# A change to a kernel

A Trainium2 kernel in raw Bass. Each change is traced through the code before it is run; then its result is given, and at the end why.

## The inputs

From the reference program:

~~~python
D_MODEL = 1024
BATCH = 1
SEQ = 512
DEPTH = 1
N_META = 16
N_HEADS = 8
HEAD_DIM = 128
ATTN_WIDTH = N_HEADS * HEAD_DIM
N_IDX_HEADS = 8
IDX_DIM = 64
TOPK_MAX = 256
CONV_WIDTH = D_MODEL
CONV_K = 3
D_FF = ((8 * D_MODEL // 3 + 255) // 256) * 256
Q_BLOCK = 128
EPS = 1e-6
IDX_SCALE = (N_IDX_HEADS ** -0.5) * (IDX_DIM ** -0.5)
_PROJ_SIZES = [ATTN_WIDTH, ATTN_WIDTH, ATTN_WIDTH,
               N_IDX_HEADS * IDX_DIM, IDX_DIM, N_IDX_HEADS,
               CONV_WIDTH, CONV_WIDTH, CONV_WIDTH,
               D_MODEL, D_MODEL]
PROJ_WIDTH = int(sum(_PROJ_SIZES))
PROJ_SPLITS = [int(s) for s in np.cumsum(_PROJ_SIZES)[:-1]]
CHUNK = 64
MIX = D_MODEL
W_LRU = MIX // 2
LRU_BLOCKS = 8
LRU_BW = W_LRU // LRU_BLOCKS
LRU_C = 8.0
CONV_A = 4
SB_HEADS = 4
SB_DH = MIX // 4 // SB_HEADS
SB_W = SB_HEADS * SB_DH
DF_HEADS = 4
DF_DV = MIX // 4 // DF_HEADS
DF_DQK = DF_DV // 2
DF_W = DF_HEADS * DF_DV
D_FF_2 = ((8 * D_MODEL // 3 + 255) // 256) * 256
CONV_FF = 3
def setup_inputs(seed=0):
    out = dict(first_inputs(seed))
    for name, value in second_inputs(seed + 1).items():
        if name != "x":
            out[name + "_2"] = value
    return out
def setup_inputs(seed=0):
    import zlib
    import numpy as np
    out = dict(_drawn_inputs(seed))
    spreads = {}
    factors = {'norm_ffn_g': 3.501,
     'norm1_g_2': 3.212,
     'conv_a_b_2': 8.476,
     'b_rgate_2': 35.903,
     'b_igate_2': 33.338,
     'lam_k1_2': 8.0,
     'subln_g_2': 28.665,
     'norm2_g_2': 11.413,
     'conv_ff_b_2': 23.593,
     'final_g_2': 22.953}
    for name, (base, spread) in spreads.items():
        noise = np.random.default_rng([zlib.crc32(name.encode()), seed]).standard_normal(out[name].shape)
        drawn = base * np.exp(spread * noise) if base else spread * noise
        out[name] = __import__('jax').numpy.asarray(drawn.astype(out[name].dtype))
    for name, factor in factors.items():
        out[name] = (out[name] * factor).astype(out[name].dtype)
    return out
~~~

## The kernel

This version passes the check below. Parts that the changes do not touch are left out, as marked.

~~~python
from contextlib import ExitStack
import numpy as np
import concourse.bass as bass
from concourse import mybir
F32 = mybir.dt.float32
F32R = mybir.dt.float32r
I32 = mybir.dt.int32
ALU = mybir.AluOpType
ACT = mybir.ActivationFunctionType
AX = mybir.AxisListType
P = 128
D = 1024
KC = D // P
T = 512
META = 16
N = T + META
HALF = N // 2
BANK = 512
QB = T // P
HEADS = 8
IDX_HEADS, IDX_DIM = 8, 64
# ... lines 22 to 28 left out
FFC = FF // P
# ... lines 30 to 32 left out
LAM_INIT = 0.8 - 0.6 * float(np.exp(-0.3 * 0))
# ... lines 34 to 45 left out
FIRST, COUNT, OWNER, LETGO = {}, {}, {}, {}
# ... lines 47 to 50 left out
    LETGO[_name] = dict(_n)
# ... lines 52 to 61 left out
DF_UNITS = [(n, b) for n in range(4) for b in range(QB)]
EXT = [META + P * (b + 1) for b in range(QB)]
# ... lines 64 to 67 left out
V_MIX, V_CW, V_FFN, V_FIN, V_N1, V_CAW, V_CAB, V_BR, V_BI, V_LAM, V_N2, V_FIN2, V_ROWS = 0, 8, 32, 40, 48, 56, 72, 76, 80, 84, 88, 96, 104
def two_blocks(nc, x, meta_tokens, norm_mix_g, w_in, w_attn_out, conv_w, w_conv_out, w_out, norm_ffn_g, w_gate,
# ... lines 70 to 72 left out
    with ExitStack() as ctx:
        def sem(name):
            return ctx.enter_context(nc.semaphore(name))
# ... lines 76 to 80 left out
        def place(reg, name, shape, dt=F32):
            nbytes = int(np.prod(shape[1:])) * 4
            t = nc.alloc_sbuf_tensor_at(name, shape, dt, offset=reg[0])
            reg[0] += (nbytes + 31) // 32 * 32
            assert reg[0] <= reg[1], (name, reg)
            return t
        def again(reg, start):
            return [start, reg[1]]
# ... lines 89 to 94 left out
        ident = solo("ident", [P, P])
        ones = solo("ones", [P, P])
        tri = solo("tri", [P, P])
        before = solo("before", [P, P])
        hide = solo("hide", [P, P])
        VEC = solo("VEC", [P, 3, P])
        eps_t = solo("eps_t", [P, 1])
        zero_t = solo("zero_t", [P, 1])
        GF1 = solo("GF1", [P, KC])
# ... lines 104 to 108 left out
        small = solo("small", [P, 128])
        DIST = solo("DIST", [P, T])
        GSUB = solo("GSUB", [P, 64])
        LAMV = solo("LAMV", [P, 4, 32])
        r_a = region(2 * 4 * KC * N)
        a0 = r_a[0]
        AH = place(r_a, "AH", [P, KC, N], F32R)
        AL = place(r_a, "AL", [P, KC, N], F32R)
# ... lines 117 to 129 left out
        XR = place(rb2, "XR", [P, QB, D])
        XM = place(rb2, "XM", [META, D])
        VR = place(rb2, "VR", [P, 3, P])
# ... lines 133 to 141 left out
        QT = place(r_q, "QT", [P, HEADS, T])
# ... lines 143 to 147 left out
        H0 = place(r_x, "H0", [P, KC, N])
# ... lines 149 to 161 left out
        rg2 = again(r_g, g0)
        QI = place(rg2, "QI", [P, 4, T])
        KI = place(rg2, "KI", [P, N])
        WIT = place(rg2, "WIT", [P, N])
        rg3 = again(r_g, g0)
# ... lines 167 to 170 left out
        S = place(r_s, "S", [P, QB, PADS + N])
        rs2 = again(r_s, s0)
        BIAS = place(rs2, "BIAS", [P, T])
        WR = place(rs2, "WR", [P, 2, 4, P])
        R = place(rs2, "R", [P, T])
        r_t = region(4 * (4 * T + QB * 256 + 2 * T + 4 * T))
        t0 = r_t[0]
        SQ = place(r_t, "SQ", [P, 2, N])
# ... lines 179 to 184 stand in the diff
        rt3 = again(r_t, t0)
        LT = place(rt3, "LT", [P, 2, N])
        CT = place(rt3, "CT", [P, 2, T])
        PT = place(rt3, "PT", [P, 2, 5 * P])
        QS = place(rt3, "QS", [P, 2, P])
        YS = place(rt3, "YS", [P, 2, P])
        rt4 = again(r_t, t0)
# ... lines 192 to 194 left out
        rt9 = again(r_t, t0)
# ... lines 196 to 198 left out
        US = place(again(r_t, rt4[0]), "US", [P, 4, T])
        SQT = place(rt4, "SQT", [P, 2, T])
        SS = place(rt4, "SS", [P, T])
        ROOT = place(rt4, "ROOT", [P, T])
        rt5 = again(r_t, t0)
        XC = place(rt5, "XC", [P, 4, T])
        OC = place(rt5, "OC", [P, QB, 256])
        L = place(rt5, "L", [P, 2, 2, T])
        rt6 = again(r_t, rt5[0])
        A2 = place(again(r_t, rt5[0]), "A2", [P, 2, T])
        OSQ = place(rt5, "OSQ", [P, QB, 256])
        VT2 = place(rt6, "VT2", [P, 2, T])
        rt8 = again(r_t, t0)
        DISTI = place(rt8, "DISTI", [P, T], I32)
# ... lines 213 to 223 stand in the diff
        h_scratch = nc.dram_tensor("h_scratch", (P, KC, T), F32).ap()
        raw_loaded = [sem(f"raw_loaded{i}") for i in range(RAW_SLOTS)]
        w_hi = sem("w_hi")
        w_ready = sem("w_ready")
        pool_seen = sem("pool_seen")
        dve_seen, act_seen = sem("dve_seen"), sem("act_seen")
        panel_done = sem("panel_done")
# ... lines 231 to 237 stand in the diff
        sq_ready = {n: sem(f"sq_ready_{n}") for n in NORMS}
        ms_added = {n: sem(f"ms_added_{n}") for n in NORMS}
        rt_ready = {n: sem(f"rt_ready_{n}") for n in NORMS}
        rstd_ready = {n: sem(f"rstd_ready_{n}") for n in NORMS}
        normed = {n: sem(f"normed_{n}") for n in NORMS}
        LATE = ["ffn", "n1", "n2", "fin2"]
        ss_added = {n: sem(f"ss_added_{n}") for n in LATE}
# ... lines 245 to 247 left out
        a_hi, a_lo = sem("a_hi"), sem("a_lo")
        b_hi, b_lo = sem("b_hi"), sem("b_lo")
        h_stored, h_loaded = sem("h_stored"), sem("h_loaded")
        ki_ready, ki_twin = sem("ki_ready"), sem("ki_twin")
        wq_done, wq_ready = sem("wq_done"), sem("wq_ready")
        idx_done, relu_done, score_step = sem("idx_done"), sem("relu_done"), sem("score_step")
# ... lines 254 to 261 left out
        small_loaded, wr_cleared = sem("small_loaded"), sem("wr_cleared")
        act_step, dve_step = sem("act_step"), sem("dve_step")
        cl_ready, lam_e, lam_ready, gate_half = sem("cl_ready"), sem("lam_e"), sem("lam_ready"), sem("gate_half")
        lam_sum, cl_exp = sem("lam_sum"), sem("cl_exp")
# ... lines 266 to 277 left out
        block = ctx.enter_context(nc.Block())
        def pick(t, i):
            return t[:, bass.ds(i, 1)].rearrange("p o n -> p (o n)")
        def chunk_of(t, i):
            return t[:, bass.ds(i, 1), 0:T].rearrange("p o n -> p (o n)")
        def cols(ap, w):
            return ap.rearrange("p (a n) -> p a n", a=2) if w == N else ap
        A_USE, B_USE = {}, {}
        for _use, _pieces in ((A_USE, [("mix", KC), ("conv", KC), ("mixed", KC), ("act0", 8), ("act1", 8), ("act2", 6), ("n2", KC)]),
                              (B_USE, [("y", KC), ("ffn", KC), ("n1", KC), ("m2", 7), ("ff0", 8), ("ff1", 8), ("ff2", 6)])):
            _b = 0
            for _n_, _c in _pieces:
                _use[_n_] = _b
                _b += _c
        M2 = {piece: i + 1 for i, piece in enumerate(["lru", "sb0", "sb1", "df0", "df1", "sb2", "sb3"])}
# ... lines 293 to 300 stand in the diff
                k, b = src.shape[0] // P, src.shape[1] // P
                sp.dma_start(RAW[:, slot, 0:k * b].rearrange("p (k b) c -> p k (b c)", b=b),
                             src.rearrange("(k p) c -> p k c", p=P)).then_inc(raw_loaded[slot], 16)
            def run(first, blocks, src):
                with sp.Fori(0, blocks) as i:
                    for j in range(RAW_SLOTS):
                        load((first + j) % RAW_SLOTS, src(i, j), first - RAW_SLOTS + 1 + j + i * RAW_SLOTS)
            def columns(w, c0, width=P):
                return lambda i, j: w[:, bass.ds(i * (4 * width) + (c0 + j * width), width)]
# ... lines 310 to 328 left out
            for name, w in (("co", w_conv_out), ("ao", w_attn_out), ("wo", w_out)):
                run(FIRST[name], 2, columns(w[0], 0))
                if name == "co":
                    sp.wait_ge(h_stored, 16)
                    sp.wait_ge(a_lo, A_USE["conv"] + KC)
                    sp.dma_start(H[:], h_scratch).then_inc(h_loaded, 16)
# ... lines 335 to 351 left out
            for b in range(QB):
                sp.wait_ge(out_ready, b + 1)
                sp.dma_start(out[0, b * P:(b + 1) * P, :], OUT[:, b]).then_inc(stored, 16)
            sp.wait_ge(stored, 16 * QB)
        @block.gpsimd
        def _(pool):
            pool.memset(ident[:], 0.0).then_inc(const_step, 1)
            pool.memset(ones[:], 1.0).then_inc(const_step, 1)
            pool.memset(hide[:], 0.0).then_inc(const_step, 1)
            pool.memset(eps_t[:], EPS).then_inc(const_step, 1)
# ... lines 362 to 372 left out
            def split(slot, w, loaded, used, p):
# ... lines 374 to 379 left out
                nc.gpsimd.tensor_tensor(WL[:, w], RAW[:, slot], WH[:, w].bitcast(F32), ALU.subtract).then_inc(w_ready, 1)
# ... lines 381 to 388 left out
        def _(pe):
            mm = nc.tensor.matmul
            def slot_of(name, i):
                return (FIRST[name] + i) % 2
            def panel(name, i, at, rhs, ready, wide=False, rows=P, kc=KC, half=None, owner=None):
                s = slot_of(name, i)
                rh, rl = rhs
                if half in (None, 0):
                    pe.wait_ge(w_ready, at + (FIRST[name] + 1))
                    who = owner or OWNER[name]
                    if owner is None:
                        pe.wait_ge(freed[who], at + (LETGO[name][who] - 1))
                parts = [(WH, rh), (WH, rl), (WL, rh)]
                last = None
                ks = range(kc) if half is None else range(half * kc // 2, (half + 1) * kc // 2)
                for k in ks:
                    if ready is not None:
                        pe.wait_ge(ready[0], ready[1] + k + 1)
                    for n, (w, a) in enumerate(parts):
                        st, sp_ = k == 0 and n == 0, k == kc - 1 and n == 2
                        if wide:
                            for h in range(2):
                                last = mm(PJ[0:rows, s, h, 0:HALF], w[:, s, k, 0:rows], a[:, k, h * HALF:(h + 1) * HALF], start=st, stop=sp_)
                        else:
                            last = mm(PJ[0:rows, s, 0, 0:T], w[:, s, k, 0:rows], a[:, k, :], start=st, stop=sp_)
                if half in (None, 1):
                    last.then_inc(panel_done, 1)
            def enter(name):
                prev = ORDER[ORDER.index(name) - 1]
                if OWNER[prev] != OWNER[name]:
                    for who in ("act", "dve"):
                        pe.wait_ge(freed[who], LETGO[name][who])
            def stage(name, rhs, ready, lead=None, **kw):
                enter(name)
                first = 0
                if lead:
                    panel(name, 0, 0, rhs, ready, half=0, **kw)
                    lead()
                    panel(name, 0, 0, rhs, ready, half=1, **kw)
                    panel(name, 1, 1, rhs, ready, **kw)
                    first = 1
                with pe.Fori(0, COUNT[name] // 2 - first) as i:
                    for j in range(2):
                        panel(name, j, i * 2 + (2 * first + j), rhs, ready, **kw)
# ... lines 433 to 465 stand in the diff
            pe.wait_ge(freed["act"], LETGO["qi"]["act"])
# ... lines 467 to 488 stand in the diff
                for j in range(2):
                    pe.wait_ge(freed["act"], i * 2 + (LETGO["v"]["act"] + j + 1))
                    pe.wait_ge(v_ready, i * 2 + (j + 1))
                    for t in range(4):
                        nc.tensor.transpose(PX[:, 0, t * P:(t + 1) * P], VTT[:, j, t * P:(t + 1) * P], ident[:])
                    nc.tensor.transpose(PX[0:META, 1, 0:P], VTT[:, j, T:N], ident[:]).then_inc(v_turned, 1)
            stage("cu", a_wide, mix, wide=True)
            stage("cc", a_wide, mix, wide=True)
            enter("gates")
# ... lines 498 to 500 left out
            def qk(i, u):
# ... lines 502 to 505 left out
                last = mm(PX[:, 0, 0:min(EXT[b], BANK)], QS[:, u % 2], head[:, 0:min(EXT[b], BANK)], start=True, stop=True)
# ... lines 507 to 509 left out
            def turn_p(i, u):
# ... lines 511 to 515 left out
                nc.tensor.transpose(TAIL_P[0:META, 0:P], LT[:, u % 2, (b + 1) * P:EXT[b]], ident[:]).then_inc(p_turned, 1)
# ... lines 517 to 524 left out
            def turn_y(i, u):
                pe.wait_ge(ys_ready, i * NU + (u + 2))
                pe.wait_ge(y_ready, i * NU + (u + 1))
                nc.tensor.transpose(TURNED_Y[:, 0:P], YS[:, u % 2], ident[:]).then_inc(y_turned, 1)
# ... lines 529 to 705 left out
            pe.wait_ge(freed["dve"], LETGO["wo2b"]["dve"])
            with pe.Fori(0, COUNT["wo2b"] // 2) as i:
                for j in range(2):
                    slot = slot_of("wo2b", j)
                    pe.wait_ge(freed["dve"], i * 2 + (LETGO["wo2b"]["dve"] - 1 + j))
# ... lines 711 to 716 left out
            for b in range(QB):
                for k in range(KC):
                    pe.wait_ge(normed["fin2"], k + 1)
# ... lines 720 to 724 left out
        def _(act):
# ... lines 726 to 728 left out
            def rows(at, tile, src, n):
                act.dma_start(VR[at:at + n, tile, :], src).then_inc(vec_loaded, 16)
            def flat(v):
                return v.rearrange("o (c p) -> (o c) p", p=P)
            for at, v in ((V_MIX, norm_mix_g), (V_FFN, norm_ffn_g), (V_N1, norm1_g), (V_CAB, conv_a_b), (V_BR, b_rgate),
                          (V_BI, b_igate), (V_LAM, lru_lambda), (V_N2, norm2_g)):
                rows(at, 0, flat(v), v.shape[1] // P)
            for at, v in ((V_FIN, norm_final_g), (V_FIN2, final_g)):
                rows(at, 0, v.rearrange("(c p) -> c p", p=P), KC)
            rows(V_CW, 0, conv_w.rearrange("o j (c p) -> (o j c) p", p=P), 3 * KC)
            rows(V_CAW, 0, conv_a_w.rearrange("o j (c p) -> (o j c) p", p=P), 4 * 4)
            taps = conv_ff_w.rearrange("o j (c p) -> (o j c) p", p=P)
            rows(0, 1, taps[0:4 * FFC], 4 * FFC)
            rows(0, 2, taps[4 * FFC:6 * FFC], 2 * FFC)
            rows(2 * FFC, 2, flat(conv_ff_b), 2 * FFC)
# ... lines 744 to 777 stand in the diff
                act.wait_ge(panel_done, at + (FIRST[name] + 1))
            after("ki", 0)
            go(cols(KI[0:64, :], N), PJ[0:64, 0, :, 0:HALF], ACT.Copy).then_inc(ki_ready, 1)
            go(cols(WIT[64:72, :], N), PJ[64:72, 0, :, 0:HALF], ACT.Copy).then_inc(freed["act"], 1)
            act.wait_ge(ki_ready, 1)
            act.dma_start(KI[64:128, :], KI[0:64, :]).then_inc(ki_twin, 16)
            def copies(name, dst, wide=False):
                with act.Fori(0, COUNT[name] // 2) as i:
                    for j in range(2):
                        s = slot_of(name, j)
                        after(name, i * 2 + j)
                        if wide:
                            go(cols(dst(i * 2 + j), N), PJ[:, s, :, 0:HALF], ACT.Copy).then_inc(freed["act"], 1)
# ... lines 791 to 804 stand in the diff
                    after("v", i * 2 + j)
                    go(cols(VTT[:, j, :], N), PJ[:, slot_of("v", j), :, 0:HALF], ACT.Copy).then_inc(freed["act"], 1)
                for j in range(2):
# ... lines 808 to 813 stand in the diff
            act.wait_ge(h_stored, 16)
            with act.Fori(0, 4) as i:
                def stage_q(u):
                    j, b = units[u]
                    g = i * NU + u
                    if u >= 2:
                        act.wait_ge(qk_done, i * NU + (u - 1))
                    go(QS[:, u % 2], QT[:, bass.ds(i * 2 + j, 1), b * P:(b + 1) * P].rearrange("p o n -> p (o n)"),
                       ACT.Copy, scale=ATT_SCALE).then_inc(qs_ready, 1)
                stage_q(0)
                stage_q(1)
                for s in range(NU + 4):
                    j = s // 2
                    if s % 2 == 1 and j < 6 and j % 3 != 0:
                        act.wait_ge(panel_done, i * 6 + (FIRST["gates"] + j + 1))
                        go(pick(GA if j % 3 == 1 else GB, i * 2 + j // 3), PJ[:, slot_of("gates", j), 0, :],
                           ACT.Tanh, scale=0.5).then_inc(freed["act"], 1)
                    if 0 <= s - 3 < NU:
# ... lines 832 to 834 left out
                        go(QT[:, bass.ds(i * 2 + units[u][0], 1), units[u][1] * P:(units[u][1] + 1) * P].rearrange("p o n -> p (o n)"),
                           TURNED_Y[:, 0:P], ACT.Copy).then_inc(y_ready, 1)
                    if 0 <= s - 1 < NU:
# ... lines 838 to 841 left out
                        go(PT[0:META, u % 2, 4 * P:5 * P], TAIL_P[0:META, 0:P], ACT.Copy).then_inc(pt_ready, 1)
# ... lines 843 to 850 left out
            act.wait_ge(freed["dve"], LETGO["co"]["dve"])
            for k in range(KC):
                go(AH[:, k, 0:T], U[:, k, META:N], ACT.Copy).then_inc(a_hi, 1)
            act.wait_ge(y_ready, 1 + HEADS * QB)
            for k in range(KC):
                go(BH[:, k], QT[:, k], ACT.Copy).then_inc(b_hi, 1)
            act.wait_ge(wr_cleared, 1)
            for g, w in enumerate((w_rgate, w_igate)):
                for r in range(2):
                    act.dma_start(WR[64 * r:64 * r + 64, g, :, 64 * r:64 * r + 64],
                                  w[0].rearrange("(c r) i o -> r i c o", r=2)[r]).then_inc(small_loaded, 16)
            with act.Fori(0, 4) as i:
                for j in range(2):
                    act.wait_ge(mixed_ready, i * 2 + (j + 1))
                    go(AH[:, bass.ds(i * 2 + j, 1), 0:T].rearrange("p o n -> p (o n)"), pick(GB, i * 2 + j), ACT.Copy).then_inc(a_hi, 1)
            def feed(norm_name, stage_name, gain, dst, hi, per=1):
                with act.Fori(0, KC // 2) as i:
                    for j in range(2):
                        c = i * 2 + j
                        if per == 1:
                            act.wait_ge(freed["dve"], c + (LETGO[stage_name]["dve"] + 1))
                        elif j == 0:
                            act.wait_ge(freed["dve"], i + (LETGO[stage_name]["dve"] + 1))
                        if dst is not None:
                            act.sem_inc(act_seen, 1)
                            go(chunk_of(dst, c), pick(H, c), ACT.Identity, bias=zero_t[:], scale=VEC[:, 0, bass.ds(c + gain, 1)]).then_inc(hi, 1)
# ... lines 877 to 911 left out
            def df_step(u):
                if u < len(DF_UNITS):
                    E = (DF_UNITS[u][1] + 1) * P
# ... lines 915 to 923 left out
                if 1 <= u <= len(DF_UNITS):
                    E = (DF_UNITS[u - 1][1] + 1) * P
# ... lines 926 to 963 left out
            def sb_softplus(n):
                act.wait_ge(act_step, 2 * n + 1)
                go(LN[:], LN[:], ACT.Exp, scale=-1.0).then_inc(act_step, 1)
                act.wait_ge(act_step, 2 * n + 2)
                go(LN[:], LN[:], ACT.Ln, bias=ones[:, 0:1]).then_inc(sb_ln, 1)
# ... lines 969 to 975 left out
            go(small[:, 80:96], small[:, 64:80], ACT.Sqrt, bias=eps_t[:], scale=1.0 / 64).then_inc(oc_root, 1)
            sb_z(1)
            sb_softplus(1)
            for n in range(4):
                act.wait_ge(sb_sum, 3 * (n + 1))
                go(Z[:, n % 2], Z[:, n % 2], ACT.Exp).then_inc(sb_w, 1)
                sb_hi(n)
                if n == 1:
                    for c in range(2):
                        act.wait_ge(oc_turned, c + 1)
                        go(BH[:, 6 + c, :], SIDE[c], ACT.Copy).then_inc(b_hi, 1)
# ... lines 987 to 991 left out
            for g, (c0, n) in enumerate(GROUPS):
                name = f"gv{g}"
                with act.Fori(0, n // 2) as i:
                    for j in range(2):
                        q = i * 2 + j
                        for m in range(2):
                            act.wait_ge(freed["dve"], i * 4 + (LETGO[name]["dve"] + 2 * j + m + 1))
                            act.sem_inc(act_seen, 1)
                            go(T1[:, 2 * j + m], US[:, 2 * j + m], ACT.Identity,
                               bias=VEC[:, 2, bass.ds(q + (2 * FFC + FFC * m + c0), 1)],
                               scale=VEC[:, 2, bass.ds(q + (FFC * m + c0), 1)]).then_inc(conv_base, 1)
                            if m == 0:
                                act.wait_ge(taps_done, i * 4 + (2 * c0 + 2 * j + 1))
                                go(SG[:, j], T1[:, 2 * j], ACT.Tanh, scale=0.5).then_inc(tanh_ready, 1)
                        act.wait_ge(ff_step, q + (FFC + c0 + 1))
                        go(pick(BH, q), T2[:, j], ACT.Copy).then_inc(b_hi, 1)
            feed("fin2", "ed2", None, None, None)
            root("fin2")
            for b in range(QB):
                act.wait_ge(out_turned, b + 1)
                go(OUT[:, b], PJ[:, b % 2].rearrange("p a n -> p (a n)"), ACT.Copy).then_inc(out_ready, 1)
        @block.vector
        def _(dve):
            ts, tt, stt = nc.vector.tensor_scalar, nc.vector.tensor_tensor, nc.vector.scalar_tensor_tensor
            for e, credit in ((freed["dve"], CREDIT), (logits_ready, 1), (ys_ready, 1)):
                dve.sem_inc(e, credit)
            steps = [0]
            def step(ins):
                ins.then_inc(dve_step, 1)
                steps[0] += 1
            def settled():
                dve.wait_ge(dve_step, steps[0])
            dve.wait_ge(consts_ready, 5)
# ... lines 1025 to 1088 stand in the diff
                dve.wait_ge(panel_done, at + (FIRST[name] + 1))
            dve.wait_ge(wq_done, 1)
            ts(WQ[:].rearrange("p b h -> p (b h)"), PB6[:, 0:QB * IDX_HEADS], IDX_SCALE, None, ALU.mult).then_inc(wq_ready, 1)
            dve.wait_ge(wq_ready, 1)
            for b in range(QB):
                sc = S[:, b, PADS:PADS + EXT[b]]
                for h in range(IDX_HEADS):
                    n = b * IDX_HEADS + h
                    dve.wait_ge(relu_done, n + 1)
                    if h == 0:
                        ts(sc, RL[:, n % 2, 0:EXT[b]], WQ[:, b, h:h + 1], None, ALU.mult).then_inc(score_step, 1)
                    else:
                        dve.wait_ge(score_step, n)
                        stt(out=sc, in0=RL[:, n % 2, 0:EXT[b]], scalar=WQ[:, b, h:h + 1], in1=sc,
                            op0=ALU.mult, op1=ALU.add).then_inc(score_step, 1)
            dve.wait_ge(score_step, QB * IDX_HEADS)
            for b in range(QB):
                own = S[:, b, PADS + EXT[b] - P:PADS + EXT[b]]
                tt(own, own, hide[:], ALU.add).then_inc(topk_step, 1)
                nc.vector.memset(S[:, b, 0:PADS], SENTINEL).then_inc(topk_step, 1)
            for b in range(QB):
                base = 2 * QB + b * 2 * ROUNDS
                row = S[:, b, 0:PADS + EXT[b]]
# ... lines 1112 to 1116 left out
                    dve.sem_inc(dve_seen, 1)
                    nc.vector.match_replace(row, MX8[:], row, TAKEN).then_inc(topk_step, 1)
            dve.wait_ge(topk_step, 2 * QB * (1 + ROUNDS // 1))
            for b in range(QB):
                m = S[:, b, PADS:PADS + EXT[b]]
                ts(m, m, TAKEN / 1.5, HIDDEN, ALU.is_gt, ALU.mult).then_inc(mask_ready, 1)
            dve.wait_ge(mask_ready, QB)
# ... lines 1124 to 1129 stand in the diff
                    after("cc", i * 2 + j)
                    u = cols(pick(U, i * 2 + j), N)
                    tt(u, u, PJ[:, slot_of("cc", j), :, 0:HALF], ALU.mult).then_inc(freed["dve"], 1)
            dve.wait_ge(mask_ready, 2 * QB)
            dve.wait_ge(freed["dve"], LETGO["gates"]["dve"])
            units = [(j, b) for j in range(2) for b in range(QB)]
            NU = len(units)
            with dve.Fori(0, 4) as i:
                def conv(j):
                    c = i * 2 + j
                    def tap(t):
                        return VEC[:, 0, bass.ds(c + (V_CW + t * KC), 1)]
                    def seen(t):
                        return U[:, bass.ds(c, 1), META - 2 + t:N - 2 + t].rearrange("p o n -> p (o n)")
                    dve.wait_ge(freed["dve"], i * 2 + (LETGO["gates"]["dve"] - 1 + j))
                    ts(CT[:, j], seen(2), tap(2), None, ALU.mult).then_inc(conv_step, 1)
                    for t in (1, 0):
                        dve.wait_ge(conv_step, i * 6 + (3 * j + 2 - t))
                        stt(out=CT[:, j], in0=seen(t), scalar=tap(t), in1=CT[:, j], op0=ALU.mult, op1=ALU.add).then_inc(conv_step, 1)
                for s in range(NU + 2):
                    if s in (1, 7):
# ... lines 1151 to 1153 left out
                        tt(U[:, bass.ds(i * 2 + j, 1), META:N].rearrange("p o n -> p (o n)"), CT[:, j],
                           PJ[:, slot_of("gates", 3 * j), 0, :], ALU.mult).then_inc(freed["dve"], 1)
                    if 0 <= s - 1 < NU:
                        u = s - 1
                        dve.wait_ge(exp_done, i * NU + (u + 1))
                        nc.vector.reciprocal(RINV[:, u % 4:u % 4 + 1], RS[:, u % 2:u % 2 + 1]).then_inc(rinv_ready, 1)
                    if 0 <= s - 2 < NU:
# ... lines 1161 to 1163 left out
                        ts(YS[:, u % 2], PB7[:, 0:P], RINV[:, u % 4:u % 4 + 1], None, ALU.mult).then_inc(ys_ready, 1)
                    if s < NU:
                        b = units[s][1]
                        dve.wait_ge(qk_done, i * NU + (s + 1))
                        tt(LT[:, s % 2, 0:EXT[b]], PX_flat[:, 0:EXT[b]], S[:, b, PADS:PADS + EXT[b]], ALU.add).then_inc(logits_ready, 1)
                        dve.wait_ge(logits_ready, i * NU + (s + 2))
                        nc.vector.tensor_reduce(NMX[:, s % 2:s % 2 + 1], LT[:, s % 2, 0:EXT[b]], AX.X, ALU.max, negate=True).then_inc(max_ready, 1)
                    if s in (0, 5):
                        conv(s // 5)
            for k in range(KC):
                dve.wait_ge(a_hi, A_USE["conv"] + k + 1)
                tt(AL[:, k, 0:T], U[:, k, META:N], AH[:, k, 0:T].bitcast(F32), ALU.subtract).then_inc(a_lo, 1)
            for k in range(KC):
                dve.wait_ge(b_hi, B_USE["y"] + k + 1)
                tt(BL[:, k], QT[:, k], BH[:, k].bitcast(F32), ALU.subtract).then_inc(b_lo, 1)
# ... lines 1179 to 1181 left out
            with dve.Fori(0, 4) as i:
                for j in range(2):
                    after("co", i * 2 + j)
                    g = pick(GB, i * 2 + j)
                    stt(out=g, in0=g, scalar=1.0, in1=PJ[:, slot_of("co", j), 0, :], op0=ALU.add, op1=ALU.mult).then_inc(freed["dve"], 1)
            with dve.Fori(0, 4) as i:
                for j in range(2):
# ... lines 1189 to 1191 left out
                    stt(out=ga, in0=ga, scalar=1.0, in1=PJ[:, slot_of("ao", j), 0, :], op0=ALU.add, op1=ALU.mult).then_inc(freed["dve"], 1)
# ... lines 1193 to 1285 left out
            def df_step(u):
                if u < len(DF_UNITS):
                    n, b = DF_UNITS[u]
                    E = (b + 1) * P
# ... lines 1290 to 1301 left out
                if 1 <= u <= len(DF_UNITS):
                    v = u - 1
                    E = (DF_UNITS[v][1] + 1) * P
# ... lines 1305 to 1485 left out
~~~

## The check

Each version is built for the chip and then run in the instruction-level simulator with its race detector on. The run must end, and the outputs must be finite and agree with the reference within bounds. A version can fail by a data race, a semaphore race, a deadlock, NaN or inf, wrong values, a read of memory that it has not written, or a refusal by the build. The simulator fills memory that was never written with NaN and refuses most reads of bytes that still belong to an earlier tile.

## Change 1, to the kernel above

~~~diff
--- before.py
+++ after.py
@@ -179,6 +179,7 @@
         TN = place(r_t, "TN", [P, 2, N])
         RT = place(r_t, "RT", [P, N])
         RSTD = place(r_t, "RSTD", [P, N])
+        SSM = place(r_t, "SSM", [P, N])
         rt2 = again(r_t, t0)
         RL = place(rt2, "RL", [P, 2, N])
         VTT = place(rt2, "VTT", [P, 2, N])
@@ -213,11 +214,12 @@
         assert top[0] <= nc.sbuf_usable_end, top
         PJ = ctx.enter_context(nc.psum_tensor("PJ", [P, 2, 2, BANK], F32))
         PX = ctx.enter_context(nc.psum_tensor("PX", [P, 2, BANK], F32))
-        PB6 = ctx.enter_context(nc.psum_tensor("PB6", [P, BANK], F32))
-        PB7 = ctx.enter_context(nc.psum_tensor("PB7", [P, BANK], F32))
+        PB = ctx.enter_context(nc.psum_tensor("PB", [P, 2, BANK], F32))
+        PB6, PB7 = PB[:, 0, :], PB[:, 1, :]
+        INDEX_BANKS = [PX[:, :, :].rearrange("p a n -> p (a n)"), PB[:, :, :].rearrange("p a n -> p (a n)")]
         TURNED_Y, TAIL_P = PJ[:, 0, 1, :], PJ[:, 1, 1, :]
-        SB_Z = [PX[:, 0, :], PX[:, 1, :], PB6[:, :]]
-        SB_TAIL = [PB7[:, :], PJ[:, 0, 1, :], PJ[:, 1, 1, :]]
+        SB_Z = [PX[:, 0, :], PX[:, 1, :], PB6]
+        SB_TAIL = [PB7, PJ[:, 0, 1, :], PJ[:, 1, 1, :]]
         SB_OUT = PX[:, 0, :]
         SIDE = [PJ[:, 0, 1, :], PJ[:, 1, 1, :]]
         PX_flat = PX[:, :, :].rearrange("p a n -> p (a n)")
@@ -231,7 +233,8 @@
         freed = {"act": sem("freed_act"), "dve": sem("freed_dve")}
         consts_ready = sem("consts_ready")
         const_step = sem("const_step")
-        x_loaded, meta_loaded, vec_loaded = sem("x_loaded"), sem("meta_loaded"), sem("vec_loaded")
+        x_loaded = [sem(f"x_loaded{h}") for h in range(2)]
+        meta_loaded, vec_loaded, mix_summed = sem("meta_loaded"), sem("vec_loaded"), sem("mix_summed")
         xt_done, h0_ready = sem("xt_done"), sem("h0_ready")
         vec_done, vec_ready = sem("vec_done"), sem("vec_ready")
         NORMS = ["mix", "ffn", "fin", "n1", "n2", "fin2"]
@@ -293,8 +296,11 @@
         M2_PIECES = len(M2)
         @block.sync
         def _(sp):
-            sp.dma_start(XR[:], x[0].rearrange("(t p) d -> p t d", p=P)).then_inc(x_loaded, 16)
             sp.dma_start(XM[:], meta_tokens).then_inc(meta_loaded, 16)
+            for h in range(2):
+                half_d = slice(h * (D // 2), (h + 1) * (D // 2))
+                sp.dma_start(XR[:, :, half_d], x[0].rearrange("(t p) d -> p t d", p=P)[:, :, half_d]).then_inc(x_loaded[h], 16)
+            sp.wait_ge(x_loaded[0], 16)
             def load(slot, src, free):
                 if free is not None:
                     sp.wait_ge(w_ready, free)
@@ -433,33 +439,28 @@
             def late_sum(name):
                 pe.wait_ge(ss_added[name], KC + 2)
                 mm(PX[:, 0, 0:T], ones[:], SS[:], start=True, stop=True).then_inc(ss_summed[name], 1)
-            def norm(name, width):
-                for k in range(KC):
-                    pe.wait_ge(sq_ready[name], k + 1)
-                    if width == N:
-                        mm(PX[:, 0, 0:HALF], ones[:], SQ[:, k % 2, 0:HALF], start=k == 0, stop=k == KC - 1)
-                        last = mm(PX[:, 1, 0:HALF], ones[:], SQ[:, k % 2, HALF:N], start=k == 0, stop=k == KC - 1)
-                    else:
-                        last = mm(PX[:, 0, 0:T], ones[:], SQ[:, k % 2, 0:T], start=k == 0, stop=k == KC - 1)
-                    last.then_inc(ms_added[name], 1)
             a_wide = (AH[:, :, :], AL[:, :, :])
             a_x = (AH[:, :, META:N], AL[:, :, META:N])
             a_t = (AH[:, :, 0:T], AL[:, :, 0:T])
             b_t = (BH[:, :, :], BL[:, :, :])
             pe.wait_ge(consts_ready, 5)
-            pe.wait_ge(vec_loaded, 16 * 15)
-            for t, rows in enumerate((V_ROWS, 88, 88)):
-                last = nc.tensor.transpose(PB6[:, t * P:t * P + rows], VR[0:rows, t, :], ident[0:rows, 0:rows])
-            last.then_inc(vec_done, 1)
-            pe.wait_ge(x_loaded, 16)
             pe.wait_ge(meta_loaded, 16)
             for k in range(KC):
+                if k % (KC // 2) == 0:
+                    pe.wait_ge(x_loaded[k // (KC // 2)], 16)
                 if k >= 2:
                     pe.wait_ge(h0_ready, k - 1)
                 for t in range(QB):
                     nc.tensor.transpose(PJ[:, k % 2, 0, t * P:(t + 1) * P], XR[:, t, k * P:(k + 1) * P], ident[:])
                 nc.tensor.transpose(PJ[:, k % 2, 1, 0:META], XM[:, k * P:(k + 1) * P], ident[0:META, 0:META]).then_inc(xt_done, 1)
-            norm("mix", N)
+            pe.wait_ge(vec_loaded, 16 * 15)
+            for t, rows in enumerate((V_ROWS, 88, 88)):
+                last = nc.tensor.transpose(PB6[:, t * P:t * P + rows], VR[0:rows, t, :], ident[0:rows, 0:rows])
+            last.then_inc(vec_done, 1)
+            pe.wait_ge(ms_added["mix"], KC)
+            for h in range(2):
+                last = mm(PX[:, h, 0:HALF], ones[:], SSM[:, h * HALF:(h + 1) * HALF], start=True, stop=True)
+            last.then_inc(mix_summed, 1)
             mix = (a_lo, A_USE["mix"])
             panel("ki", 0, 0, a_wide, mix, wide=True, rows=IDX_DIM + IDX_HEADS)
             stage("qi", a_x, mix)
@@ -467,22 +468,29 @@
             for b in range(QB):
                 last = nc.tensor.transpose(PB6[:, b * 8:b * 8 + 8], WIT[64:72, META + b * P:META + (b + 1) * P], ident[64:72, 64:72])
             last.then_inc(wq_done, 1)
-            pe.wait_ge(freed["act"], LETGO["q"]["act"])
-            pe.wait_ge(ki_twin, 16)
-            for b in range(QB):
-                for h in range(IDX_HEADS):
-                    n, r = b * IDX_HEADS + h, 64 * (h % 2)
-                    if n >= 2:
-                        pe.wait_ge(relu_done, n - 1)
-                    dst = (PX_flat, PJ[:, 0].rearrange("p a n -> p (a n)"))[n % 2]
-                    lhs = QI[r:r + 64, h // 2, b * P:(b + 1) * P]
-                    last = mm(dst[:, 0:min(EXT[b], BANK)], lhs, KI[r:r + 64, 0:min(EXT[b], BANK)], start=True, stop=True)
-                    if EXT[b] > BANK:
-                        last = mm(dst[:, BANK:EXT[b]], lhs, KI[r:r + 64, BANK:EXT[b]], start=True, stop=True)
-                    last.then_inc(idx_done, 1)
+            def index_product(n):
+                b, h = n // IDX_HEADS, n % IDX_HEADS
+                r = 64 * (h % 2)
+                if n >= 2:
+                    pe.wait_ge(relu_done, n - 1)
+                dst = INDEX_BANKS[n % 2]
+                lhs = QI[r:r + 64, h // 2, b * P:(b + 1) * P]
+                last = mm(dst[:, 0:min(EXT[b], BANK)], lhs, KI[r:r + 64, 0:min(EXT[b], BANK)], start=True, stop=True)
+                if EXT[b] > BANK:
+                    last = mm(dst[:, BANK:EXT[b]], lhs, KI[r:r + 64, BANK:EXT[b]], start=True, stop=True)
+                last.then_inc(idx_done, 1)
+            enter("q")
+            per_half = QB * IDX_HEADS // (2 * COUNT["q"])
+            for h in range(2 * COUNT["q"]):
+                panel("q", h // 2, h // 2, a_x, mix, half=h % 2)
+                if h == 0:
+                    pe.wait_ge(freed["act"], LETGO["q"]["act"])
+                    pe.wait_ge(ki_twin, 16)
+                    pe.wait_ge(wq_ready, 1)
+                for n in range(h * per_half, (h + 1) * per_half):
+                    index_product(n)
+            stage("k", a_wide, mix, wide=True)
             pe.wait_ge(relu_done, QB * IDX_HEADS)
-            stage("q", a_x, mix)
-            stage("k", a_wide, mix, wide=True)
             with pe.Fori(0, 4) as i:
                 for j in range(2):
                     panel("v", j, i * 2 + j, a_wide, mix, wide=True)
@@ -744,34 +752,28 @@
             act.dma_start(GSUB[:], subln_g[0].partition_broadcast(P)).then_inc(small_loaded, 16)
             for n, v in enumerate((lam_q1, lam_k1, lam_q2, lam_k2)):
                 act.dma_start(LAMV[:, n, :], v[0].partition_broadcast(P)).then_inc(small_loaded, 16)
+            def square(k):
+                act.wait_ge(h0_ready, k + 1)
+                if k >= 2:
+                    act.wait_ge(ms_added["mix"], k - 1)
+                go(SQ[:, k % 2], H0[:, k], ACT.Square).then_inc(sq_ready["mix"], 1)
+            for k in range(KC):
+                act.wait_ge(xt_done, k + 1)
+                go(H0[:, k, META:N], PJ[:, k % 2, 0, :], ACT.Copy)
+                go(H0[:, k, 0:META], PJ[:, k % 2, 1, 0:META], ACT.Copy).then_inc(h0_ready, 1)
+                if k >= 1:
+                    square(k - 1)
+            square(KC - 1)
+            act.dma_start(h_scratch, H0[:, :, META:N]).then_inc(h_stored, 16)
             act.wait_ge(vec_done, 1)
             for t, n in enumerate((V_ROWS, 4 * FFC, 4 * FFC)):
                 last = go(VEC[:, t, 0:n], PB6[:, t * P:t * P + n], ACT.Copy)
             last.then_inc(vec_ready, 1)
-            act.wait_ge(cl_ready, 1)
-            go(small[:, 4:8], small[:, 0:4], ACT.Exp, scale=-1.0).then_inc(cl_exp, 1)
-            act.wait_ge(lam_sum, 1)
-            go(small[:, 42:44], small[:, 40:42], ACT.Exp).then_inc(lam_e, 1)
+            act.wait_ge(mix_summed, 1)
+            go(cols(RT[:], N), PX[:, :, 0:HALF], ACT.Sqrt, bias=eps_t[:], scale=1.0 / D).then_inc(rt_ready["mix"], 1)
             for k in range(KC):
-                act.wait_ge(xt_done, k + 1)
-                go(H0[:, k, META:N], PJ[:, k % 2, 0, :], ACT.Copy)
-                go(H0[:, k, 0:META], PJ[:, k % 2, 1, 0:META], ACT.Copy).then_inc(h0_ready, 1)
-            act.wait_ge(h0_ready, KC)
-            act.dma_start(h_scratch, H0[:, :, META:N]).then_inc(h_stored, 16)
-            def norm(name, src, width, src_ready, split, per=1):
-                for k in range(KC):
-                    act.wait_ge(src_ready[0], src_ready[1] + k // per + 1)
-                    if k >= 2:
-                        act.wait_ge(ms_added[name], k - 1)
-                    go(SQ[:, k % 2, 0:width], src[:, k, :], ACT.Square).then_inc(sq_ready[name], 1)
-                act.wait_ge(ms_added[name], KC)
-                ms = PX[:, :, 0:HALF] if width == N else PX[:, 0, 0:T]
-                go(cols(RT[:, 0:width], width), ms, ACT.Sqrt, bias=eps_t[:], scale=1.0 / D).then_inc(rt_ready[name], 1)
-                if split:
-                    for k in range(KC):
-                        act.wait_ge(normed[name], k + 1)
-                        go(AH[:, k, 0:width], TN[:, k % 2, 0:width], ACT.Copy).then_inc(a_hi, 1)
-            norm("mix", H0, N, (h0_ready, 0), True)
+                act.wait_ge(normed["mix"], k + 1)
+                go(AH[:, k], TN[:, k % 2], ACT.Copy).then_inc(a_hi, 1)
             def slot_of(name, i):
                 return (FIRST[name] + i) % 2
             def after(name, at):
@@ -791,14 +793,17 @@
                         else:
                             go(dst(i * 2 + j), PJ[:, s, 0, :], ACT.Copy).then_inc(freed["act"], 1)
             copies("qi", lambda c: pick(QI, c))
-            for n in range(QB * IDX_HEADS):
-                b = n // IDX_HEADS
-                act.wait_ge(idx_done, n + 1)
-                if n >= 2:
-                    act.wait_ge(score_step, n - 1)
-                src = (PX_flat, PJ[:, 0].rearrange("p a n -> p (a n)"))[n % 2]
-                go(RL[:, n % 2, 0:EXT[b]], src[:, 0:EXT[b]], ACT.Relu).then_inc(relu_done, 1)
-            copies("q", lambda c: pick(QT, c))
+            per_half = QB * IDX_HEADS // (2 * COUNT["q"])
+            for h in range(2 * COUNT["q"]):
+                for n in range(h * per_half, (h + 1) * per_half):
+                    E = EXT[n // IDX_HEADS]
+                    act.wait_ge(idx_done, n + 1)
+                    if n >= 2:
+                        act.wait_ge(score_step, n - 1)
+                    go(RL[:, n % 2, 0:E], INDEX_BANKS[n % 2][:, 0:E], ACT.Relu).then_inc(relu_done, 1)
+                if h % 2 == 1:
+                    after("q", h // 2)
+                    go(QT[:, h // 2], PJ[:, slot_of("q", h // 2), 0, :], ACT.Copy).then_inc(freed["act"], 1)
             copies("k", lambda c: pick(KT, c), wide=True)
             with act.Fori(0, 4) as i:
                 for j in range(2):
@@ -808,6 +813,10 @@
                     act.wait_ge(v_turned, i * 2 + (j + 1))
                     go(V[:, 0:4, bass.ds((i * 2 + j) * P, P)], PX[:, 0, :].rearrange("p (t d) -> p t d", t=4), ACT.Copy)
                     go(V[0:META, 4, bass.ds((i * 2 + j) * P, P)], PX[0:META, 1, 0:P], ACT.Copy).then_inc(v_ready, 1)
+            act.wait_ge(cl_ready, 1)
+            go(small[:, 4:8], small[:, 0:4], ACT.Exp, scale=-1.0).then_inc(cl_exp, 1)
+            act.wait_ge(lam_sum, 1)
+            go(small[:, 42:44], small[:, 40:42], ACT.Exp).then_inc(lam_e, 1)
             copies("cu", lambda c: pick(U, c), wide=True)
             units = [(j, b) for j in range(2) for b in range(QB)]
             NU = len(units)
@@ -1025,64 +1034,26 @@
             step(nc.vector.tensor_copy(DIST[:], DISTI[:]))
             settled()
             step(stt(out=DIST[:], in0=DIST[:], scalar=-1.0, in1=DIST[:], op0=ALU.mult, op1=ALU.max))
+            for k in range(KC):
+                dve.wait_ge(sq_ready["mix"], k + 1)
+                if k == 0:
+                    nc.vector.tensor_copy(SSM[:], SQ[:, 0]).then_inc(ms_added["mix"], 1)
+                else:
+                    dve.wait_ge(ms_added["mix"], k)
+                    tt(SSM[:], SSM[:], SQ[:, k % 2], ALU.add).then_inc(ms_added["mix"], 1)
             dve.wait_ge(vec_ready, 1)
-            step(tt(GF1[:], VEC[:, 0, V_FIN:V_FIN + KC], VEC[:, 0, V_N1:V_N1 + KC], ALU.mult))
-            lam = VEC[:, 0, V_LAM:V_LAM + 4]
-            stt(out=small[:, 0:4], in0=lam, scalar=-1.0, in1=lam, op0=ALU.mult, op1=ALU.max).then_inc(cl_ready, 1)
-            dve.wait_ge(small_loaded, 16 * 5)
-            step(tt(LAMV[:, 0, :], LAMV[:, 0, :], LAMV[:, 1, :], ALU.mult))
-            step(tt(LAMV[:, 2, :], LAMV[:, 2, :], LAMV[:, 3, :], ALU.mult))
-            settled()
-            nc.vector.tensor_reduce(small[:, 40:42], LAMV[:, 0:4:2, :], AX.X, ALU.add).then_inc(lam_sum, 1)
-            dve.wait_ge(cl_exp, 1)
-            e, z, z2, q = small[:, 4:8], small[:, 8:12], small[:, 12:16], small[:, 28:32]
-            z = small[:, 32:36]
-            z2 = small[:, 36:40]
-            q = small[:, 8:12]
-            step(ts(q, e, 2.0, None, ALU.add))
-            settled()
-            step(nc.vector.reciprocal(z, q))
-            settled()
-            step(tt(z, z, e, ALU.mult))
-            settled()
-            step(tt(z2, z, z, ALU.mult))
-            settled()
-            step(ts(q, z2, 1.0 / 15, None, ALU.mult))
-            for m in (13, 11, 9, 7, 5, 3):
-                settled()
-                step(stt(out=q, in0=q, scalar=1.0 / m, in1=z2, op0=ALU.add, op1=ALU.mult))
-            settled()
-            step(stt(out=q, in0=q, scalar=1.0, in1=z, op0=ALU.add, op1=ALU.mult))
-            step(ts(small[:, 12:16], lam, -1.0, 0.0, ALU.mult, ALU.max))
-            settled()
-            step(stt(out=q, in0=q, scalar=2.0, in1=small[:, 12:16], op0=ALU.mult, op1=ALU.add))
-            settled()
-            step(ts(small[:, 16:20], q, -4.0, None, ALU.mult))
-            step(ts(small[:, 20:24], q, 4.0, None, ALU.mult))
-            step(ts(small[:, 24:28], VEC[:, 0, V_BR:V_BR + 4], 0.5, None, ALU.mult))
-            step(ts(small[:, 28:32], VEC[:, 0, V_BI:V_BI + 4], 0.5, None, ALU.mult))
-            step(ts(GSUB[:], GSUB[:], 1.0 - LAM_INIT, None, ALU.mult))
-            dve.wait_ge(lam_e, 1)
-            step(tt(small[:, 44:45], small[:, 43:44], small[:, 42:43], ALU.subtract))
-            settled()
-            step(ts(small[:, 44:45], small[:, 44:45], LAM_INIT, None, ALU.subtract))
-            settled()
-            def norm(name, src, gain, width, split):
-                dve.wait_ge(rt_ready[name], 1)
-                nc.vector.reciprocal(RSTD[:, 0:width], RT[:, 0:width]).then_inc(rstd_ready[name], 1)
-                dve.wait_ge(rstd_ready[name], 1)
-                for k in range(KC + 1):
-                    if k < KC:
-                        dst = TN[:, k % 2, 0:width] if split else src[:, k, :]
-                        if split and k >= 2:
-                            dve.wait_ge(a_lo, A_USE[name] + k - 1)
-                        stt(out=dst, in0=src[:, k, :], scalar=VEC[:, 0, gain + k:gain + k + 1], in1=RSTD[:, 0:width],
-                            op0=ALU.mult, op1=ALU.mult).then_inc(normed[name], 1)
-                    if k >= 1 and split:
-                        dve.wait_ge(a_hi, A_USE[name] + k)
-                        tt(AL[:, k - 1, 0:width], TN[:, (k - 1) % 2, 0:width], AH[:, k - 1, 0:width].bitcast(F32),
-                           ALU.subtract).then_inc(a_lo, 1)
-            norm("mix", H0, V_MIX, N, True)
+            dve.wait_ge(rt_ready["mix"], 1)
+            nc.vector.reciprocal(RSTD[:], RT[:]).then_inc(rstd_ready["mix"], 1)
+            dve.wait_ge(rstd_ready["mix"], 1)
+            for k in range(KC + 1):
+                if k < KC:
+                    if k >= 2:
+                        dve.wait_ge(a_lo, A_USE["mix"] + k - 1)
+                    stt(out=TN[:, k % 2], in0=H0[:, k], scalar=VEC[:, 0, V_MIX + k:V_MIX + k + 1], in1=RSTD[:],
+                        op0=ALU.mult, op1=ALU.mult).then_inc(normed["mix"], 1)
+                if k >= 1:
+                    dve.wait_ge(a_hi, A_USE["mix"] + k)
+                    tt(AL[:, k - 1], TN[:, (k - 1) % 2], AH[:, k - 1].bitcast(F32), ALU.subtract).then_inc(a_lo, 1)
             def slot_of(name, i):
                 return (FIRST[name] + i) % 2
             def after(name, at):
@@ -1124,6 +1095,48 @@
             for b in range(QB):
                 own = S[:, b, PADS + EXT[b] - P:PADS + EXT[b]]
                 tt(own, own, hide[:], ALU.min).then_inc(mask_ready, 1)
+            dve.wait_ge(vec_ready, 1)
+            step(tt(GF1[:], VEC[:, 0, V_FIN:V_FIN + KC], VEC[:, 0, V_N1:V_N1 + KC], ALU.mult))
+            lam = VEC[:, 0, V_LAM:V_LAM + 4]
+            stt(out=small[:, 0:4], in0=lam, scalar=-1.0, in1=lam, op0=ALU.mult, op1=ALU.max).then_inc(cl_ready, 1)
+            dve.wait_ge(small_loaded, 16 * 5)
+            step(tt(LAMV[:, 0, :], LAMV[:, 0, :], LAMV[:, 1, :], ALU.mult))
+            step(tt(LAMV[:, 2, :], LAMV[:, 2, :], LAMV[:, 3, :], ALU.mult))
+            settled()
+            nc.vector.tensor_reduce(small[:, 40:42], LAMV[:, 0:4:2, :], AX.X, ALU.add).then_inc(lam_sum, 1)
+            dve.wait_ge(cl_exp, 1)
+            e, z, z2, q = small[:, 4:8], small[:, 8:12], small[:, 12:16], small[:, 28:32]
+            z = small[:, 32:36]
+            z2 = small[:, 36:40]
+            q = small[:, 8:12]
+            step(ts(q, e, 2.0, None, ALU.add))
+            settled()
+            step(nc.vector.reciprocal(z, q))
+            settled()
+            step(tt(z, z, e, ALU.mult))
+            settled()
+            step(tt(z2, z, z, ALU.mult))
+            settled()
+            step(ts(q, z2, 1.0 / 15, None, ALU.mult))
+            for m in (13, 11, 9, 7, 5, 3):
+                settled()
+                step(stt(out=q, in0=q, scalar=1.0 / m, in1=z2, op0=ALU.add, op1=ALU.mult))
+            settled()
+            step(stt(out=q, in0=q, scalar=1.0, in1=z, op0=ALU.add, op1=ALU.mult))
+            step(ts(small[:, 12:16], lam, -1.0, 0.0, ALU.mult, ALU.max))
+            settled()
+            step(stt(out=q, in0=q, scalar=2.0, in1=small[:, 12:16], op0=ALU.mult, op1=ALU.add))
+            settled()
+            step(ts(small[:, 16:20], q, -4.0, None, ALU.mult))
+            step(ts(small[:, 20:24], q, 4.0, None, ALU.mult))
+            step(ts(small[:, 24:28], VEC[:, 0, V_BR:V_BR + 4], 0.5, None, ALU.mult))
+            step(ts(small[:, 28:32], VEC[:, 0, V_BI:V_BI + 4], 0.5, None, ALU.mult))
+            step(ts(GSUB[:], GSUB[:], 1.0 - LAM_INIT, None, ALU.mult))
+            dve.wait_ge(lam_e, 1)
+            step(tt(small[:, 44:45], small[:, 43:44], small[:, 42:43], ALU.subtract))
+            settled()
+            step(ts(small[:, 44:45], small[:, 44:45], LAM_INIT, None, ALU.subtract))
+            settled()
             dve.wait_ge(freed["act"], LETGO["cc"]["act"])
             with dve.Fori(0, 4) as i:
                 for j in range(2):
~~~

### Trace

1. Hunks in order, without judgement.
- Placement: adds `SSM` [P, N] after `RSTD` in region `r_t`.
- PSUM: `PB6`, `PB7` become views of one `PB` [P, 2, BANK]; `INDEX_BANKS` holds flat PX and flat PB.
- Semaphores: `x_loaded` becomes two; `mix_summed` is new.
- Sync queue: XM first, then XR in two column halves, then a wait on `x_loaded[0]`.
- PE: `norm` goes; the VR transposes move behind the x transposes; two matmuls of `ones` by `SSM`; index products interleave with halves of the q panels.
- ACT: squares interleave with the H0 copies; the VEC copy follows; Relu interleaves with the q copies; the two small Exps move behind v.
- DVE: adds the squares into SSM before `vec_ready`; the small-vector arithmetic moves behind the masks.

2. Space in `r_t`. The region has 4*(2048+1024+1024+2048) = 24576 bytes. SQ takes 4224, TN 4224, RT 2112, RSTD 2112 and SSM 2112, in all 14784. It fits. PSUM still has 4+2+2 = 8 banks.

3. Are the views legal? `PB6` is now an access pattern, sliced as `PB6[:, t * P:t * P + rows]`. `TURNED_Y[:, 0:P]` is the same kind of view of PJ. `INDEX_BANKS[n % 2][:, 0:E]` slices a flat view as `PX_flat` is sliced. The largest product has EXT[3] = 528 and is split at 512, so each matmul stays in one bank. No fault.

4. XR halves. Half 0 holds columns 0 to 511, chunks k = 0..3; PE waits for `x_loaded[0]` at k=0 and for `x_loaded[1]` at k=4, each to the full 16. Each semaphore has one DMA. XM is covered by `meta_loaded`. The 15 row loads still match `16 * 15`.

5. PJ reuse in the transposes. At k=2 PE waits `h0_ready` 1, at k=7 it waits 6; ACT raises it after both copies out of chunk k-2. `square(k)` waits `h0_ready` k+1 before reading H0. ACT order is copy 0, copy 1, square 0, ..., copy 7, square 6, square 7. Copy k needs only `xt_done`, which needs `h0_ready` k-1, already given. No cycle.

6. SQ slots and SSM. `square(2)` waits `ms_added` 1, that is, DVE has read SQ slot 0. DVE at k=0 copies and increments to 1; at k=1 it waits for 1 before the read of SSM; at k=7 it waits for 7. PE waits for 8. This closes the same-engine read-after-write, which the Trainium skill's VectorE page says needs a semaphore. The PE sum goes to PX banks 0 and 1, ACT reads it after `mix_summed`, and `rt_ready` leads to `RSTD`.

7. What else lives in the bytes of SQ? SQ is the first tile placed after `t0 = r_t[0]`, at t0+0..4223. `rt8 = again(r_t, t0)` and `DISTI = place(rt8, "DISTI", [P, T], I32)` put DISTI at t0+0..2047, inside SQ[:, 0] (2112 bytes). DVE reads it in `step(nc.vector.tensor_copy(DIST[:], DISTI[:]))`, after `consts_ready` 5. ACT writes the same bytes in `go(SQ[:, k % 2], H0[:, k], ACT.Square)` for k=0.
What ordered them before? ACT had `act.wait_ge(cl_ready, 1)` ahead of all squares, and DVE raised `cl_ready` after the DISTI copy and its `settled()`. That wait is now behind the v stage.

8. Does another path order them? Before `square(0)` ACT waits on `xt_done` 1, `xt_done` 2 and `h0_ready` 1. `h0_ready` is ACT's own. `xt_done` comes from PE, which has waited on `consts_ready`, `meta_loaded` and `x_loaded[0]`. The two loads are sync DMAs with no DVE wait ahead. `consts_ready` 5 is what DVE itself waits for ahead of the copy, so the copy cannot be among its causes. For k=0 there is no `ms_added` wait. The printed lines give no edge from DVE's read of DISTI to ACT's write of SQ[:, 0]. ACT lines 726 to 728 are left out, but they stood there before. In simulated time DVE is probably first, since x must travel through DMA; but time is not order. The suspicion stands: a write after a read, unordered.

9. Index products. `per_half` = 32/16 = 2. At h=0 PE runs q panel 0, k=0..3, then waits for all qi frees, `ki_twin` 16 and `wq_ready`, then products 0 and 1. `wq_ready` covers DVE's read of PB6 before product 1 overwrites it. Product 2 waits `relu_done` 1, product 31 waits 30: two destinations, each read before reuse. The open q accumulation is in PJ, another bank, so `start=True` in PX or PB cannot clear it. `half=1` has no start at k=4 and raises `panel_done` once.

10. Deadlock there? ACT does Relu 0..3, then waits for q panel 0, which PE finishes before product 2. Panel 2 at h=4 needs q panel 0 freed; ACT frees it after Relu 3, which needs `score_step` 2, given by DVE independently. At h=15 ACT does Relu 30 and 31, then panel 7. All counts meet. PE's wait for `relu_done` 32 before v guards PX.

11. The moved small arithmetic. ACT after v waits for `cl_ready` and `lam_sum`; DVE reaches them after top-k, which needs only scores. DVE then waits `cl_exp` and `lam_e`, both behind ACT's v copies, and v needs nothing of DVE beyond the scores. No cycle. `steps[0]` is counted as code is emitted, so `settled()` remains right. Whether left-out lines call the removed `norm` cannot be seen.

12. Weighing. Arithmetic, counts and space close. The one open access is SQ[:, 0] over DISTI: removing the early `cl_ready` wait removed the only visible ordering. It is met early, on the first square, and a race detector that works by ordering should report it on every schedule. The forecast is a data race; the residual chance of passing rests on the detector looking only at actual overlap or on a left-out wait.

Verdict before the run: it fails with a data race (chance of passing: 14 in 100).

### Result

The version failed with a data race.

~~~text
RaceCondition: Single-core race (core 0)
WRITE(SQ_106) without proper synchronization with prior op READ(DISTI_134) which is DVE instruction #1, but this WRITE is only synchronized with DVE instructions through #0.
Prior Instruction I-7052 : DVE TensorCopy wait:S[consts_ready]>=5 out=[dt.float32@DIST_67_set:[[512, 128], [1, 512]]] in=[dt.int32@DISTI_134_set:[[512, 128], [1, 512]]]  update:S[dve_step]++1
Current Instruction I-5565 : ACT Activation wait:S[h0_ready]>=1 out=[dt.float32@SQ_106_set:[[1056, 128], [1, 528]]] in=[dt.float32@H0_90_set:[[4224, 128], [1, 528]], 0, 1, 0] func=ActivationFunctionType.Square  update:S[sq_ready_mix]++1
~~~

## Trying a fix

Steps 7 and 8 found this fault: READ(DISTI_134), DVE instruction #1 in I-7052, and WRITE(SQ_106) in I-5565. A repair must make ACT wait for that read; its own `dve_step` increment, the first `step`, serves without restoring the early Exp work.

~~~diff
--- before.py
+++ after.py
@@ -753,4 +753,5 @@
             for n, v in enumerate((lam_q1, lam_k1, lam_q2, lam_k2)):
                 act.dma_start(LAMV[:, n, :], v[0].partition_broadcast(P)).then_inc(small_loaded, 16)
+            act.wait_ge(dve_step, 1)
             def square(k):
                 act.wait_ge(h0_ready, k + 1)
~~~

The copy out of DISTI is the first `step`, so count 1 means that its read is over before any square. The next increment follows `settled()`, so later counts are ordered after the counted one. DVE needs only `consts_ready` there, which makes a deadlock unlikely. No space or other count changes. The remaining risk is a second fault among the moved arithmetic, the index products or left-out lines. Chance of passing: 85 in 100.

The patched version passed the check.

The run confirms that the wait orders the pair and that no second fault shows in the simulator; the patched version was not run on a chip. It cures the fault. Placed ahead of the loop, it also orders the H0 copies behind that read, though they do not touch `SQ`. Before `square(0)` would be enough. The try's sentence that a repair must make ACT wait for that read is too strict: `SQ` and `DISTI` at places that do not overlap would need no order between these two accesses. The index and moved-arithmetic hunks were not tested alone.

## Why change 1 failed

Engines run in parallel and are ordered through semaphores only, as the Trainium skill's architecture page states. A write over bytes that another engine reads therefore needs a wait behind that read. Before the change `act.wait_ge(cl_ready, 1)` and `act.wait_ge(lam_sum, 1)` both gave it.

On a chip nothing would hold ACT back, and squares landing first would spoil `DIST`. How often is not known.

The trace in hindsight. The forecast was right, and by the real cause. Steps 7 and 8 decided it.

Step 12 is false in "removed the only visible ordering": `act.wait_ge(lam_sum, 1)` also stood ahead of the squares, and DVE raises that semaphore after the same read, so two waits went.

Step 11's "v needs nothing of DVE beyond the scores" rested on left-out owner and credit tables. The patched version passed, which bears out steps 9 to 11 in the simulator and shows that no left-out line needs the removed `norm`.

To carry over. When a change moves or removes a cross-engine wait, list every tile whose bytes, or PSUM banks, overlap those that the waiting engine touches after the wait's old place. For each access on another engine that has to come first, where at least one of the two accesses writes or both touch one PSUM bank and quadrant, find a chain of waits that still orders it first.
